# A change to a kernel

A Trainium2 kernel in Tile. Each change is traced through the code before it is run; then its result is given, and at the end why.

## The inputs

From the reference program:

~~~python
D_MODEL = 1024
BATCH = 1
SEQ = 256
DEPTH = 2
GRID_W = 64
CTX_LEN = 256
HEAD_DIM = 64
N_MIXERS = 4
GROUP_W = D_MODEL // N_MIXERS
HEADS = GROUP_W // HEAD_DIM
KV_HEADS_A = HEADS // 2
KV_HEADS_D = HEADS // 2
DIFF_DIM = HEAD_DIM // 2
WINDOW = 128
BLOCK_Q = 128
NA_ROWS = 8
NA_COLS = 16
ROPE_BASE = 10000.0
N_EXPERTS = 16
N_EXPERT_GROUPS = 4
EXPERTS_PER_GROUP = N_EXPERTS // N_EXPERT_GROUPS
TOP_K = 2
D_EXPERT = D_MODEL // 2
MOE_BLOCK = 256
ADA_CHUNKS = 6
EPS = 1e-6
NEG = -1e30
F32 = jnp.float32
COL_SIZES = (HEADS * HEAD_DIM, KV_HEADS_A * HEAD_DIM, KV_HEADS_A * HEAD_DIM,
             HEADS * HEAD_DIM, HEADS * HEAD_DIM, HEADS * HEAD_DIM,
             HEADS * 2 * DIFF_DIM, HEADS * 2 * DIFF_DIM, HEADS * HEAD_DIM,
             HEADS * HEAD_DIM, KV_HEADS_D * HEAD_DIM, KV_HEADS_D * HEAD_DIM)
D_IN = sum(COL_SIZES)
kernel_name = "hybrid_headgroup_diffusion_moe_trunk"
_drawn_inputs = setup_inputs
def setup_inputs(seed: int = 0) -> dict:
    key = jax.random.key(seed)
    ks = jax.random.split(key, 23)
    D = D_MODEL
    def nrm(k, shape, s):
        return jax.random.normal(k, shape, jnp.float32) * s
    def gain(k, shape):
        return 1.0 + 0.02 * jax.random.normal(k, shape, jnp.float32)
    return {
        "x": nrm(ks[0], (BATCH, SEQ, D), 1.0),
        "c": nrm(ks[1], (BATCH, D), 1.0),
        "ctx": nrm(ks[2], (BATCH, CTX_LEN, D), 1.0),
        "c_ctx": nrm(ks[3], (D,), 1.0),
        "ada_w": nrm(ks[4], (DEPTH, D, ADA_CHUNKS * D), 0.25 * D ** -0.5),
        "ada_b": nrm(ks[5], (DEPTH, ADA_CHUNKS * D), 0.02),
        "norm_mix_g": gain(ks[6], (DEPTH, D)),
        "norm_ffn_g": gain(ks[7], (DEPTH, D)),
        "w_in": nrm(ks[8], (DEPTH, D, D_IN), D ** -0.5),
        "qk_g_win": gain(ks[9], (DEPTH, 2, HEAD_DIM)),
        "qk_g_na": gain(ks[10], (DEPTH, 2, HEAD_DIM)),
        "qk_g_diff": gain(ks[11], (DEPTH, 2, DIFF_DIM)),
        "qk_g_gqa": gain(ks[12], (DEPTH, 2, HEAD_DIM)),
        "sink_win": nrm(ks[13], (DEPTH, HEADS), 0.5),
        "rpb_na": nrm(ks[14], (DEPTH, HEADS, 2 * NA_ROWS - 1, 2 * NA_COLS - 1), 0.1),
        "lambda_diff": nrm(ks[15], (DEPTH, 4, DIFF_DIM), 0.1),
        "out_gain": gain(ks[16], (DEPTH, D)),
        "w_out": nrm(ks[17], (DEPTH, D, D), D ** -0.5),
        "router_w": nrm(ks[18], (D, N_EXPERTS), D ** -0.5),
        "router_b": nrm(ks[19], (N_EXPERTS,), 0.01),
        "w_gate": nrm(ks[20], (DEPTH, N_EXPERTS, D, D_EXPERT), D ** -0.5),
        "w_up": nrm(ks[21], (DEPTH, N_EXPERTS, D, D_EXPERT), D ** -0.5),
        "w_down": nrm(ks[22], (DEPTH, N_EXPERTS, D_EXPERT, D), D_EXPERT ** -0.5),
    }
def setup_inputs(seed=0):
    import zlib
    import numpy as np
    out = dict(_drawn_inputs(seed))
    spreads = {}
    factors = {'norm_mix_g': 5.553,
     'norm_ffn_g': 3.436,
     'qk_g_win': 8.0,
     'qk_g_na': 8.0,
     'qk_g_diff': 8.0,
     'qk_g_gqa': 8.0,
     'sink_win': 8.0,
     'rpb_na': 6.792,
     'lambda_diff': 4.655,
     'out_gain': 8.0}
    for name, (base, spread) in spreads.items():
        noise = np.random.default_rng([zlib.crc32(name.encode()), seed]).standard_normal(out[name].shape)
        drawn = base * np.exp(spread * noise) if base else spread * noise
        out[name] = __import__('jax').numpy.asarray(drawn.astype(out[name].dtype))
    for name, factor in factors.items():
        out[name] = (out[name] * factor).astype(out[name].dtype)
    return out
~~~

## The kernel

This version passes the check below. Parts that the changes do not touch are left out, as marked.

~~~python
import math
from contextlib import ExitStack, nullcontext
import numpy as np
import concourse.bass as bass
import concourse.tile as tile
from concourse import mybir
from concourse.ap import dram_disjoint_views
from concourse.masks import make_identity
F32 = mybir.dt.float32
F32R = mybir.dt.float32r
F16 = mybir.dt.float16
BF16 = mybir.dt.bfloat16
I32 = mybir.dt.int32
AF = mybir.ActivationFunctionType
OP = mybir.AluOpType
AX = mybir.AxisListType
D = 1024
L = 2
SEQ = 256
CTX = 256
D_IN = 2560
NE = 16
FF = 512
EPS = 1e-6
NEG = -1e30
CAPS = (96, 64)
NA = 3
NC = (0, 5)
ND = 1
NB = ((4, 5, 7, 3, 6, 8, 2, 1, 0), (1, 3, 4, 0, 5, 2, 6, 7, 8))
PK = dict(c=(0, 16), nmg=(16, 16), og=(32, 16), rw=(48, 128), nfg=(176, 16), ab=(192, 16))
PKN = 208
RW = dict(g=(0, 2 * 448), sink=(896, 8), rb=(904, 16), lam=(920, 256))
RWN = 1176
CN = dict(rope=(0, 2 * 192), bm=(384, 64))
CNN = 448
GROUPS = ("C", "B", "A", "D")
CHUNKS = dict(A=("Aq", "Akv"), B=("Bq", "Bk", "Bv"), C=("Cq", "Ck", "Cv"), D=("Dq", "Dkv"))
ADAN = (0, 3, 5, 5, 4, 4, 5, 5, 4, 5)
CH = dict(Aq=0, Akv=256, Bq=512, Bk=768, Bv=1024, Cq=1280, Ck=1536, Cv=1792, Dq=2048, Dkv=2304)
YC = dict(A=0, B=2, C=4, D=6)
def body(tc, a, dbg=None):
    nc = tc.nc
    ctx = ExitStack()
    V, S, G, PE = nc.vector, nc.scalar, nc.gpsimd, nc.tensor
    def pool(name, bufs=1, space=None, stack=None, side=None):
        kw = {} if space is None else dict(space=space)
        if side is not None:
            kw["side"] = side
        return (stack or ctx).enter_context(tc.tile_pool(name=name, bufs=bufs, reuse_waits="tile", **kw))
# ... lines 51 to 53 left out
    ring_a = pool("ring")
    t4k = pool("t4k")
    ps = pool("ps", space=bass.MemoryType.PSUM)
    def psum(tag):
        return ps.tile([128, 512], F32, name=tag, bufs=dict(mm=2, ada=1, tr=2, S=2, o=1)[tag])
    def prefer(l, *by):
        return tc.high_priority(by[l])
    rots = dict()
    def psum_x(tag, l, n):
        if l == 0:
            return psum(tag)
        rots[tag] = rots.get(tag, 0) + 1
        return psum("ada" if rots[tag] % n == 0 else tag)
# ... lines 67 to 73 left out
    def add_ring(pl, tag, order):
        rings[tag] = pl
        for i in range(len(order)):
            pl.tile([128, 2048], F32, name=f"w{tag}{i}", bufs=1)
        slots_free.extend((tag, i) for i in order)
        pump()
    def add_tile(tag, t):
        fixed[tag, 0] = t
        slots_free.append((tag, 0))
        pump()
    def slot(x):
        return fixed[x] if x in fixed else rings[x[0]].tile([128, 2048], F32, name=f"w{x[0]}{x[1]}", bufs=1)
    def drop_ring(tag):
        assert all(x[0] != tag for x in used)
        slots_free[:] = [x for x in slots_free if x[0] != tag]
    def stream(out, in_):
        with tc.issue_after(state["dma"]) if state["dma"] is not None else nullcontext():
            state["dma"] = nc.sync.dma_start(out, in_).ins
# ... lines 92 to 104 left out
    def next_w(nm):
        if not issued:
            pump()
        n, tag, t = issued.pop(0)
        assert n == nm, (n, nm)
        used.append(tag)
        return t
    def done_w(n=1):
        for _ in range(n):
            slots_free.append(used.pop(0))
        pump()
    ada_q = []
    def jobs_ada(n):
        for _ in range(n):
            l, cg, k = ada_q.pop(0)
            jobs.append((f"ada{l}{cg}", 2048, a["ada_w"][l, 128 * k:128 * k + 128, 2048 * cg:2048 * cg + 2048]))
# ... lines 121 to 126 left out
    def job_in(l, nm):
        jobs.append((f"in{l}{nm}", 256, a["w_in"][l, :, CH[nm]:CH[nm] + 256]))
# ... lines 129 to 151 left out
    pk = const.tile([128, PKN], F32, name="pk")
    nc.scalar.dma_start(pk, a["pk"])
    tab = const.tile([128, 2048], F32, name="tab")
    rw, cn, tri = tab[:, 0:RWN], tab[:, RWN:RWN + CNN], tab[:, RWN + CNN:RWN + CNN + 256]
    def pkv(nm):
        o, n = PK[nm]
        return pk[:, o:o + n]
    def rwv(nm):
        o, n = RW[nm]
        return rw[:, o:o + n]
    scr2 = const.tile([128, 2, 8, 32], F32, name="sc")
    sc, rwp = scr2[:, 0], scr2[:, 1]
    V.memset(sc, 0.0)
    e1 = small.tile([128, 16], F32, name="c_e", bufs=1)
# ... lines 166 to 169 left out
    X = {}
    def load_X(p, src, ts, dma):
        xx = p.tile([128, len(ts), D], F32, name=f"x{ts[0]}")
        for i, t in enumerate(ts):
            X[t] = xx[:, i]
            dma(X[t], src[128 * t:128 * t + 128])
        return xx
    ident = const.tile([128, 128], F32, name="ident")
    make_identity(nc, ident)
    identr = const.tile([128, 128], F32R, name="identr")
    V.tensor_copy(identr, ident)
    sel4 = const.tile([128, 16], F32, name="sel4")
# ... lines 182 to 184 left out
    iot = const.tile([128, 128], F32, name="iot")
    G.iota(iot, pattern=[[1, 128]], base=0, channel_multiplier=0, allow_small_or_imprecise_dtypes=True)
    iot1 = const.tile([128, 128], F32, name="iot1")
    G.iota(iot1, pattern=[[1, 128]], base=1, channel_multiplier=0, allow_small_or_imprecise_dtypes=True)
    pcol = const.tile([128, 1], F32, name="pcol")
    G.iota(pcol, pattern=[[1, 1]], base=0, channel_multiplier=1, allow_small_or_imprecise_dtypes=True)
    mhalf = const.tile([128, 32], F32, name="mhalf")
    V.memset(mhalf, -0.5)
    def late_consts():
        C = {}
        C["upper"] = const.tile([128, 128], BF16, name="upper")
        V.tensor_scalar(C["upper"], iot, pcol, None, op0=OP.is_gt)
        C["ones_b"] = const.tile([128, 128], BF16, name="ones_b")
        V.memset(C["ones_b"], 1.0)
        C["ind2"] = const.tile([128, 2], F32, name="ind2")
# ... lines 200 to 202 left out
        C["sel"] = const.tile([128, 4, 128], F32, name="selm")
# ... lines 204 to 211 left out
        half = C["half"] = const.tile([128, 2], F32, name="half")
# ... lines 213 to 215 left out
        for nm, n, b in (("rep64", 64, 0), ("rep32", 32, 64)):
            C[nm] = const.tile([128, 128], F16, name=nm)
# ... lines 218 to 220 left out
        C["offs"] = const.tile([128, 2], F32, name="offs")
        V.memset(C["offs"][:, 0:1], 1024.0)
        V.memset(C["offs"][:, 1:2], 2048.0)
        C["tid"] = const.tile([128, 4, 2], F32, name="tid")
# ... lines 225 to 227 left out
        C["tok"] = const.tile([128, 2], F32, name="tok")
        for t in range(2):
            V.tensor_scalar(C["tok"][:, t:t + 1], pcol, 128.0 * t, None, op0=OP.add)
        C["tie"] = const.tile([128, 4, 4], F32, name="tie")
# ... lines 232 to 238 left out
    def rsqrt(out, x, d, c=1.0):
        V.tensor_scalar(x, x, 1.0 / (d * c * c), EPS / (c * c), op0=OP.mult, op1=OP.add)
        state["pow"] = G.tensor_tensor(out, x, mhalf[:x.shape[0], :x.shape[1]], op=OP.pow).ins
    modT = [const.tile([128, 2, 32], F32, name=f"modT{l}") for l in range(L)]
    amd = dram.tile([32, 512], F32, name="amd")
    acur = {}
    def ada_step(scr):
        l, cg, k = ada_run.pop(0)
        if k == 0:
            acur["p"] = psum("ada")
            ab = acur["b"] = scr.tile([128, 512], F32, name="abr")
# ... lines 250 to 272 left out
    def ada_block(j, scr):
# ... lines 274 to 281 left out
        ab = scr.tile([128, 512], F32, name="abk", bufs=2)
# ... lines 283 to 290 left out
    def mod_row(l, s, which):
        return ((l * 2 + (which - 2) // 2) * 2 + s) * 4 + 2 * (which % 2)
    def bcast(dst, l, s, which, dma=nc.scalar.dma_start):
        r0 = mod_row(l, s, which)
        dma(dst.rearrange("p (r n) -> p r n", r=2), amd[r0:r0 + 2].unsqueeze(0).to_broadcast([128, 2, 512]))
    T = {}
    lamt = const.tile([128, 4], F32, name="lamt")
    GA = dict(Aq=(0, 64), Ak=(64, 64), Dq=(128, 64), Dk=(192, 64), Cq=(256, 32), Ck=(288, 32), Bq=(320, 64), Bk=(384, 64))
    def gv(l, nm):
        o, n = GA[nm]
        return rw[:, 448 * l + o:448 * l + o + n]
# ... lines 302 to 316 left out
    def lambdas(l):
        lam_init = 0.8 - 0.6 * math.exp(-0.3 * l)
        lp = rwv("lam")[:, 128 * l:128 * l + 128].rearrange("p (a b n) -> p a b n", a=2, b=2)
        t = small.tile([128, 2, 32], F32, name="lm", bufs=1)
        V.tensor_mul(t, lp[:, :, 0], lp[:, :, 1])
        V.tensor_reduce(lamt[:, 0:2], t, axis=AX.X, op=OP.add)
        S.activation(lamt[:, 0:2], lamt[:, 0:2], AF.Exp)
        V.tensor_sub(lamt[:, 2:3], lamt[:, 0:1], lamt[:, 1:2])
        V.tensor_scalar(lamt[:, 3:4], lamt[:, 2:3], lam_init, -1.0, op0=OP.add, op1=OP.mult)
        return lam_init
    def stat(t, scr):
        ss = small.tile([128, 2], F32, name="ss")
        junk = scr.tile([128, 512], F32, name="z", bufs=2).bitcast(BF16)
        S.activation(junk, X[t], AF.Square, accum_out=ss[:, 0:1])
        rsqrt(ss[:, 1:2], ss[:, 0:1], D)
        return ss[:, 1:2]
    def make_hT(l, hTh, hTl, scr, ready):
        gs = small.tile([128, 2, 8], F32, name="gs", bufs=1)
        for s in range(2):
            xns = []
            for t in (2 * s, 2 * s + 1):
                ready(t)
                r = stat(t, scr)
                xn = scr.tile([128, D], F32, name="xn", bufs=4)
# ... lines 341 to 345 left out
            for kp in range(4):
                pt = psum("tr").rearrange("p (k t n) -> p k t n", k=2, t=2)
                f = scr.tile([128, 2, 256], F32, name="hfull", bufs=2)
# ... lines 349 to 359 left out
    SC = 0.125
    cnt = dict(ev=0, lo=0)
    def evac(out, in_, every=3):
        cnt["ev"] += 1
        if cnt["ev"] % every == 0:
            V.tensor_copy(out, in_)
        else:
            S.activation(out, in_, AF.Copy)
    def split_w(nm, pl, tag, bufs):
        w = next_w(nm)
        wp = []
        for q in range(4):
            x = pl.tile([128, 2, 2, 256], F32R, name=tag, bufs=bufs)
            r = w[:, 2 * q:2 * q + 2]
            S.activation(x[:, 0], r, AF.Copy)
            cnt["lo"] += 1
            (G if cnt["lo"] % 4 == 0 else V).tensor_sub(x[:, 1], r, x[:, 0].bitcast(F32))
            wp.append(x)
        done_w()
        return wp
    def products(acc, hT, wp, t, ks, first=True, last=True):
        hh, hl = hT
        c = slice(128 * t, 128 * t + 128)
        for k in ks:
            for i, (lh, rh) in enumerate(((hh, 0), (hl, 0), (hh, 1))):
                PE.matmul(acc, lhsT=lh[:, k, c], rhs=wp[k // 2][:, rh, k % 2], start=first and k == 0 and i == 0,
                          stop=last and k == 7 and i == 2)
    def begin(hT, scr, ws):
        hTh, hTl = hT
        gs = small.tile([128, 2, 8], F32, name="gs", bufs=1)
        xns = []
        def norm(t):
            r = stat(t, scr)
            xn = scr.tile([128, D], F32, name="xn", bufs=4)
            V.tensor_scalar(xn, X[t], r, None, op0=OP.mult)
            xns.append(xn)
# ... lines 396 to 399 left out
        for kp in range(4):
# ... lines 401 to 407 left out
            for s in range(2):
                pt = psum("tr").rearrange("p (k t n) -> p k t n", k=2, t=2)
                f = scr.tile([128, 2, 256], F32, name="hfull", bufs=2)
# ... lines 411 to 426 left out
    class Mixer:
        def __init__(self, l, need_ctx, lam_init):
            self.l, self.need_ctx, self.lam_init = l, need_ctx, lam_init
            self.Vt, self.q, self.k, self.yT = {}, {}, {}, {}
            self.nq = 512 if need_ctx else 256
            self.pending = []
# ... lines 433 to 451 left out
        def flush(self):
            while self.pending:
                self.pending.pop(0)()
        def heads(self, nm, g, nh, d, rope, isq, v=None):
            l, stg = self.l, self.stg
            tiles = list(range(4)) if (not isq or self.need_ctx) else [0, 1]
            W = nh * d
# ... lines 459 to 462 left out
            dst = [self.st.tile([128, 4, nq], F32R, name=tag, bufs=self.nst[tag]) for _ in range(units // 4)]
            def done(t, acc):
                u = stg.tile([128, 256], F32, name="u", bufs=6 if self.need_ctx else 4)[:, :W]
                S.activation(u, acc[:, :W], AF.Copy)
                sq = stg.tile([128, 256], F32, name="sq", bufs=2)[:, :W]
                S.activation(sq, acc[:, :W], AF.Square)
                ss = small.tile([128, 16], F32, name="hss", bufs=4)
# ... lines 470 to 474 left out
                with prefer(self.l, -150, -100):
                    u3 = u.rearrange("p (h d) -> p h d", d=d)
                    if rope and t < 2:
                        t2 = stg.tile([128, 256], F32, name="sq", bufs=2)[:, :W]
# ... lines 479 to 490 left out
                def later():
                    with prefer(self.l, -100, 0):
                        nb = units // 4
                        hb = nh // nb
                        for b in range(nb):
                            uh = u3[:, hb * b:hb * b + hb]
                            sk = stg.tile([128, 4, 128], F32R, name="sk", bufs=3)
# ... lines 498 to 520 left out
        def chunks(self, key):
# ... lines 522 to 525 left out
            v = self.st.tile([128, 4, 256], F32, name="v", bufs=2)
# ... lines 527 to 533 left out
        def scores(self, key, unit_q, units_k, t, k0):
            s = psum("S")
            n = len(units_k)
            for i, uk in enumerate(units_k):
                PE.matmul(s[:, k0:512], lhsT=self.q[key][unit_q // 4][:, unit_q % 4, 128 * t:128 * t + 128],
                          rhs=self.k[key][uk // 4][:, uk % 4, k0:512], start=i == 0, stop=i == n - 1)
            return s
        def put_PT(self, p, k0, PT, cols):
            n = (512 - k0) // 128
            pt = psum("tr").rearrange("p (q n) -> p q n", n=128)
            for i in range(n):
                PE.transpose(pt[:, i], p[:, k0 + 128 * i:k0 + 128 * i + 128], ident)
            evac(PT[:, 0:n, cols:cols + 128], pt[:, :n])
        def soft(self, s, t, k0, key, h, z, scale=-1.0):
            nm = small.tile([128, 4], F32, name="nm")
# ... lines 549 to 552 left out
            if key == "B" and lat:
                bb = self.sm.tile([128, 256], F32, name="bb", bufs=3 if self.need_ctx else 2)
# ... lines 555 to 568 left out
            p = self.sm.tile([128, 512], F32, name="p", bufs=4)
# ... lines 570 to 574 left out
        def attend(self, key, st):
# ... lines 576 to 581 left out
            Z = small.tile([128, 8], F32, name="Z", bufs=2)
            sq = self.sm.tile([128, 512], F32, name="sqo", bufs=1)
            oT = self.sm.tile([128, 512], F32, name="oT", bufs=1)
            for j in range(2):
                PTs = [self.sm.tile([128, 4, 256], F32, name="PT", bufs=self.nPT) for _ in range(2)]
                for tt in range(2):
                    for c in range(2):
# ... lines 589 to 595 left out
                        else:
                            cs = -(32 ** -0.5)
                            p = self.soft(self.scores(key, 2 * h, [2 * h], t, k0), t, k0, key, h, z, cs)
                            lr = small.tile([128, 2], F32, name="lr")
# ... lines 600 to 617 left out
            zr = small.tile([128, 8], F32, name="zr", bufs=2)
            V.reciprocal(zr, Z)
            n2 = small.tile([128, 8], F32, name="n2", bufs=2)
# ... lines 621 to 623 left out
            r = small.tile([128, 8], F32, name="go", bufs=2)
# ... lines 625 to 634 left out
            fs = small.tile([8, 128], F32, name="fs", bufs=2)
# ... lines 636 to 640 left out
            if key not in self.yT:
                n = 0 if self.need_ctx else GROUPS.index(key) % 2
                if n == 0:
                    self.yt = t4k.tile([128, 2, 2, 256], F32, name="t4k", bufs=4)
# ... lines 645 to 650 left out
        def out_pass(self, keys, w, ts, gate, scr, eng):
            for t in ts:
                for h in range(2):
# ... lines 654 to 658 left out
                    z = scr.tile([128, 512], F32, name="z", bufs=2)
# ... lines 660 to 663 left out
    h2d = [dram.tile([512 - 256 * l, D], F32, name=f"h2d{l}") for l in range(L)]
    yd = [dram.tile([1024 - 512 * l, D], F32, name=f"yd{l}") for l in range(L)]
    x1d = dram.tile([256, D], F32, name="x1d")
    EQ = (nc.gpsimd, nc.gpsimd)
    class Moe:
        def __init__(self, l, tiles, pers, scr):
            self.l, self.tiles, self.scr = l, tiles, scr
            nt = self.nt = len(tiles)
            CAP = self.CAP = CAPS[l]
            self.posm = pers.tile([128, nt, NE], F32, name="posm")
            self.mx = pers.tile([128, 2], F32, name="mx")
            self.mxi = pers.tile([1, 1], I32, name="mxi")
            self.persistent(pers)
            self.score = scr.tile([128, nt, 16], F32, name="score")
            ns = nt // 2
            self.gs = pers.tile([128, ns, 8], F32, name="gs")
            self.rwm, self.cb = [], scr.tile([128, ns, 16], F32, name="cb")
            for s in range(ns):
                V.scalar_tensor_tensor(self.gs[:, s], modT[l][:, s, 24:32], 1.0, pkv("nfg")[:, 8 * l:8 * l + 8],
                                       op0=OP.add, op1=OP.mult)
                rwm = scr.tile([128, 8, 32], F32, name=f"rwm{s}")
# ... lines 685 to 690 left out
                cc = scr.tile([16, 128], F32, name="cc")
# ... lines 692 to 695 left out
        def persistent(self, pers):
            nt, CAP = self.nt, self.CAP
            self.wts = pers.tile([128, nt, 2], F32, name="wts")
            self.idx_g = pers.tile([CAP, NE], I32, name="idxg")
            self.idx64 = pers.tile([128, NE], I32, name="idx64")
            self.idx32 = pers.tile([128, NE], I32, name="idx32") if CAP > 64 else None
            self.idv = pers.tile([128, nt, NE, 2], F16, name="idv")
            self.isl = pers.tile([128, 2, 2, NE], F32, name="isl")
# ... lines 704 to 706 left out
            nfg = scr.tile([128, D], F32, name="h2", bufs=3)
            nc.scalar.dma_start(nfg, bass.AP(tensor=a["norm_ffn_g"].tensor, offset=a["norm_ffn_g"].offset + l * D,
                                             ap=[[0, 128], [1, D]]))
            for s in range(2):
                gb = self.gb[s] = scr.tile([128, D], F32, name=f"gb{s}")
                sb = self.sb[s] = scr.tile([128, D], F32, name=f"sb{s}")
# ... lines 713 to 715 left out
        def keep(self, i, t, r):
            h2 = self.scr.tile([128, D], F32, name="h2", bufs=3)
            nc.scalar.activation(h2, X[t], AF.Copy, scale=r)
            G.tensor_tensor(h2, h2, self.gb[t // 2], op=OP.mult)
            G.tensor_tensor(h2, h2, self.sb[t // 2], op=OP.add)
            nc.sync.dma_start(h2d[self.l][128 * i:128 * i + 128], h2)
        def token_tile(self, t):
# ... lines 723 to 725 left out
            xT = scr.tile([128, 8, 128], F32, name="h2T", bufs=1)
# ... lines 727 to 736 left out
            lg = scr.tile([128, 128], F32, name="lg", bufs=2)
# ... lines 738 to 743 left out
        def route(self):
# ... lines 745 to 750 left out
            sel = scr.tile([128, nt, 16], F32, name="sel")
            V.tensor_add(sel, score, rwv("rb").unsqueeze(1).to_broadcast([128, nt, 16]))
            def rank(src, g, nm):
                d = scr.tile([128, 512], F32, name="z", bufs=2)[:, :nt * g * 16].rearrange("p (n i j) -> p n i j", i=4, j=4)
                V.tensor_sub(d, src.unsqueeze(2).to_broadcast([128, nt * g, 4, 4]),
                             src.unsqueeze(3).to_broadcast([128, nt * g, 4, 4]))
                V.tensor_tensor(d, d, C["tie"].unsqueeze(1).to_broadcast([128, nt * g, 4, 4]), op=OP.is_gt)
                rk = scr.tile([128, nt * g, 4], F32, name="r" + nm)
                V.tensor_reduce(rk, d, axis=AX.X, op=OP.add)
                return rk
# ... lines 761 to 763 left out
            gsc = scr.tile([128, nt * 4], F32, name="gsc")
# ... lines 765 to 768 left out
            Mb = scr.tile([128, nt, 16], BF16, name="Mb")
            M = scr.tile([128, nt, 16], F32, name="M")
            oh = scr.tile([128, 2, nt, 16], F32, name="oh")
# ... lines 772 to 787 left out
        def tables(self, oh, M, pp):
# ... lines 789 to 793 left out
            wv = scr.tile([128, 2, nt, 16], F32, name="wv")
            w2 = scr.tile([128, 2, nt], F32, name="w2")
            wsum = scr.tile([128, nt], F32, name="wsum")
            def rest():
                V.tensor_mul(wv, oh, score.unsqueeze(1).to_broadcast([128, 2, nt, 16]))
                V.tensor_reduce(w2, wv, axis=AX.X, op=OP.add)
                V.tensor_add(wsum, w2[:, 0], w2[:, 1])
                V.reciprocal(wsum, wsum)
                V.tensor_mul(self.wts.rearrange("p t k -> p k t"), w2, wsum.unsqueeze(1).to_broadcast([128, 2, nt]))
                V.tensor_reduce(self.mx[:, 0:1], pp[:, n16:n16 + 16], axis=AX.X, op=OP.max)
                V.tensor_copy(self.mxi, self.mx[0:1, 0:1])
            self.rest = rest
        def slot_batch(self, e0, n):
# ... lines 807 to 813 left out
            dd = scr.tile([128, 8], F16, name="dd", bufs=2)
# ... lines 815 to 824 left out
        def start(self):
            self.slot_batch(0, 2)
            self.gsl = []
            for i in range(2):
                gt = t4k.tile([128, D], F32, name="t4k", bufs=4)
                G.memset(gt, 0.0)
                self.gsl.append(gt)
                self.gather(gt[:self.CAP], self.idx_g[:, i:i + 1])
        def slots(self, n, pos_ap, idv_ap, p_i, scr):
            nt = self.nt
            for i in range(nt):
                o_ = scr.tile([128, 128], F16, name="ohs", bufs=4)
                V.tensor_scalar(o_[:, :n], iot1[:, :n], pos_ap(i), None, op0=OP.is_equal)
                PE.matmul(p_i, lhsT=o_[:, :n], rhs=idv_ap(i), start=i == 0, stop=i == nt - 1)
        def gather(self, gt, ix):
            G.indirect_dma_start(out=gt, out_offset=None, in_=h2d[self.l][:, :],
                                 in_offset=bass.IndirectOffsetOnAxis(ap=ix, axis=0),
                                 bounds_check=128 * self.nt - 1, oob_is_err=False)
        def scatter(self, ix, y, parts, view=None):
            yo, n = (yd[self.l] if view is None else self.ydv[view]), 256 * self.nt
            if view is not None and view >= 2 * NE - 2:
                yo, n = yo[:768], 768
            state["sc"] = G.indirect_dma_start(out=yo.rearrange("r (h n) -> (r h) n", h=parts),
                                 out_offset=bass.IndirectOffsetOnAxis(ap=ix, axis=0),
                                 in_=y, in_offset=None, bounds_check=n * parts - 1, oob_is_err=False).ins
        def to_xT(self, gt, n):
            xT = self.p2.tile([128, 8, 128], F32, name="xT", bufs=2)[:, :, :n]
            for hk in range(2):
                pt = psum("tr").rearrange("p (q n) -> p q n", n=128)
                for k in range(4):
                    PE.transpose(pt[:, k, :n], gt[:n, 512 * hk + 128 * k:512 * hk + 128 * k + 128], ident[:n, :n])
                evac(xT[:, 4 * hk:4 * hk + 4], pt[:, :, :n], every=2)
            return xT
        def tokens(self, e):
            xT = self.to_xT(self.gsl[e % 2], self.CAP)
            if e == 0:
                self.slot_batch(2, 2)
            if e + 2 < NE:
                self.gather(self.gsl[e % 2][:self.CAP], self.idx_g[:, e + 2:e + 3])
            return xT
        def first(self, e, between=None):
            l, CAP = self.l, self.CAP
            xT = self.xt.pop(e)
            pa = psum("mm")
            pb = psum(("ada", "o")[e % 2]) if CAP > 64 else None
            for hk in range(2):
                w = [next_w(f"e{l}"), next_w(f"e{l}")]
                for k in range(4):
                    for c in range(2):
                        PE.matmul(pa[64 * c:64 * c + 64], lhsT=xT[:, 4 * hk + k, 0:64], rhs=w[c][:, k],
                                  start=hk == 0 and k == 0, stop=hk == 1 and k == 3)
                if CAP > 64:
                    for k in range(4):
                        for c in range(4):
                            PE.matmul(pb[32 * c:32 * c + 32, 0:256], lhsT=xT[:, 4 * hk + k, 64:96],
                                      rhs=w[c // 2][:, k, 256 * (c % 2):256 * (c % 2) + 256],
                                      start=hk == 0 and k == 0, stop=hk == 1 and k == 3)
                done_w(2)
                if hk == 0 and between is not None:
                    between()
            return pa, pb
        def tk(self):
            t = t4k.tile([128, D], F32, name="t4k", bufs=4)
            self.sg2 = t[64:128, 0:256]
            return t[0:64, 0:512], t[0:64, 512:1024]
        def wide(self):
            t = t4k.tile([128, D], F32, name="t4k", bufs=4)
            return t[:, 0:512], t[:, 512:1024]
        def hidden(self, pa, pb):
            p2 = self.p2
            sg, h = self.tk()
            S.activation(sg, pa[0:64], AF.Silu)
            V.tensor_mul(h, sg, pa[64:128])
            pt = psum("tr").rearrange("p (q n) -> p q n", n=64)
            n = 4
            for k in range(4):
                PE.transpose(pt[:, k], h[:, 128 * k:128 * k + 128], ident[0:64, 0:64])
            if pb is not None:
                h2 = p2.tile([64, 256], F32, name="hh2", bufs=2)
                S.activation(self.sg2, pb[0:64, 0:256], AF.Silu)
                V.tensor_mul(h2, self.sg2, pb[64:128, 0:256])
                for k in range(2):
                    PE.transpose(pt[:, 4 + k], h2[:, 128 * k:128 * k + 128], ident[0:64, 0:64])
                n = 6
            hT = p2.tile([128, 8 if self.CAP > 64 else 4, 64], F32, name="hT", bufs=2 if self.CAP > 64 else 1)
            S.activation(hT[:, :n], pt[:, :n], AF.Copy)
            self.hT = hT
# ... lines 912 to 931 left out
        def gates(self, e):
            g = self.p2.tile([128, 768], F32, name="gsel", bufs=2)
            for i, h in ((0, slice(0, 512)), (1, slice(512, 768)))[:2 if self.CAP > 64 else 1]:
                S.activation(g[:, h], self.g5[1][:, h], AF.Copy, scale=self.isl[:, i, 1, e:e + 1])
                V.scalar_tensor_tensor(g[:, h], self.g5[0][:, h], self.isl[:, i, 0, e:e + 1], g[:, h],
                                       op0=OP.mult, op1=OP.add)
            return g
        def store(self, e, py, py2):
            p2 = self.p2
            g = self.gates(e)
            y = p2.tile([128, 512], F32, name="y", bufs=2)
            V.tensor_mul(y, py, g[:, 0:512])
            self.scatter(self.idx64[:, e:e + 1], y, 2, 2 * e)
            if py2 is not None:
                y2 = p2.tile([128, 256], F32, name="y2", bufs=2)
                state["y"] = V.tensor_mul(y2, py2[:, 0:256], g[:, 512:768]).ins
                self.scatter(self.idx32[:, e:e + 1], y2, 4, 2 * e + 1)
        def experts(self, p2):
            self.p2, self.xt = p2, {}
            self.start()
            self.fetch(0)
            p = self.first(0, lambda: self.fetch(1))
            for e in range(NE):
                if e % 4 == 0 and e + 4 < NE:
                    self.slot_batch(e + 4, 4)
                q = self.next(e, p)
                self.second(e)
                if e == NE - 1:
                    self.early = {t: t4k.tile([128, D], F32, name="t4k", bufs=4) for t in range(2)}
                    for t in range(2):
                        with tc.issue_after(state["sc"]):
                            EQ[t].dma_start(self.early[t], self.rows(t, 0))
                p = q
        def fetch(self, e):
            if e < NE:
                self.xt[e] = self.tokens(e)
        def next(self, e, p):
            def between():
                self.hidden(*p)
                self.fetch(e + 2)
            if e + 1 < NE:
                return self.first(e + 1, between)
            self.hidden(*p)
        def overflow(self):
            l, nt, CAP, p2 = self.l, self.nt, self.CAP, self.p2
            state["dma"] = None
            v = nc.values_load(self.mxi[:1, :1], min_val=0, max_val=512)
            with tc.If(v > CAP):
                ecol = p2.tile([128, 1], F32, name="ecol")
                V.memset(ecol, 0.0)
                with tc.For_i(0, NE, 1) as ei:
                    eq = p2.tile([128, 16], F32, name="eq")
                    V.tensor_scalar(eq, iot[:, 0:16], ecol, None, op0=OP.is_equal)
                    V.tensor_scalar(ecol, ecol, 1.0, None, op0=OP.add)
                    pe_ = p2.tile([128, nt, 16], F32, name="pe_")
                    eqb = eq.unsqueeze(1).to_broadcast([128, nt, 16])
                    V.tensor_mul(pe_, self.posm, eqb)
                    pos = p2.tile([128, nt], F32, name="pos")
                    V.tensor_reduce(pos, pe_, axis=AX.X, op=OP.add)
                    idc = p2.tile([128, nt, 2], F16, name="idc")
                    for k in range(2):
                        V.tensor_mul(pe_, self.idv[:, :, :, k], eqb)
                        idf = p2.tile([128, nt], F32, name="idf")
                        V.tensor_reduce(idf, pe_, axis=AX.X, op=OP.add)
                        V.tensor_copy(idc[:, :, k], idf)
                    for b in range(-(-(128 * nt - CAP) // 128)):
                        posb = p2.tile([128, nt], F32, name="posb")
                        V.tensor_scalar(posb, pos, -float(CAP + 128 * b), None, op0=OP.add)
                        pi = psum("o")
                        self.slots(128, lambda i: posb[:, i:i + 1], lambda i: idc[:, i], pi[:, 0:2], p2)
                        ix = p2.tile([128, 2], I32, name="ix")
                        V.tensor_add(ix, pi[:, 0:2], C["offs"])
                        self.gather(self.gsl[0], ix[:, 0:1])
                        y = self.general(ei, self.to_xT(self.gsl[0], 128))
                        for c in range(2):
                            h = slice(512 * c, 512 * c + 512)
                            z = p2.tile([128, 512], F32, name="y", bufs=2)
                            for s, op in enumerate((OP.is_ge, OP.is_lt)):
                                ms = p2.tile([128, 1], F32, name="ms")
                                V.tensor_scalar(ms, ix[:, 1:2], 512.0, None, op0=op)
                                g = p2.tile([128, 512], F32, name="wk", bufs=2)
                                r = mod_row(l, s, 5) + c
                                nc.sync.dma_start(g, amd[r:r + 1].to_broadcast([128, 512]))
                                if s:
                                    V.scalar_tensor_tensor(z, g, ms, z, op0=OP.mult, op1=OP.add)
                                else:
                                    V.tensor_scalar(z, g, ms, None, op0=OP.mult)
                            V.tensor_mul(y[:, h], y[:, h], z)
                        self.scatter(ix[:, 1:2], y, 1)
        def general(self, ei, xT):
            l, p2 = self.l, self.p2
            pgs = []
            for nm in ("w_gate", "w_up"):
                pg = psum("mm")
                for k in range(8):
                    wk = p2.tile([128, 1, 512], F32, name="wk", bufs=2)
                    nc.sync.dma_start(wk, a[nm][l, bass.ds(ei, 1), 128 * k:128 * k + 128].rearrange("e p n -> p e n"))
                    PE.matmul(pg, lhsT=xT[:, k], rhs=wk[:, 0], start=k == 0, stop=k == 7)
                pgs.append(pg)
            sg, h = self.wide()
            S.activation(sg, pgs[0], AF.Silu)
            V.tensor_mul(h, sg, pgs[1])
            pt = psum("tr").rearrange("p (q n) -> p q n", n=128)
            for k in range(4):
                PE.transpose(pt[:, k], h[:, 128 * k:128 * k + 128], ident)
            hT = p2.tile([128, 4, 128], F32, name="hT", bufs=2)
            S.activation(hT, pt, AF.Copy)
            y = p2.tile([128, D], F32, name="yo")
            for hf in range(2):
                py = psum("S")
                for f in range(4):
                    wk = p2.tile([128, 1, 512], F32, name="wk", bufs=2)
                    nc.sync.dma_start(wk, a["w_down"][l, bass.ds(ei, 1), 128 * f:128 * f + 128,
                                                      512 * hf:512 * hf + 512].rearrange("e p n -> p e n"))
                    PE.matmul(py, lhsT=hT[:, f], rhs=wk[:, 0], start=f == 0, stop=f == 3)
                V.tensor_copy(y[:, 512 * hf:512 * hf + 512], py)
            return y
        def rows(self, t, k):
            r = 512 * (1 - t // 2) + 256 * (1 - k) + 128 * (t % 2)
            return yd[self.l][r:r + 128]
        def combine(self, t, scr):
# ... lines 1053 to 1055 left out
            for k in range(2):
                if k not in yy:
                    yy[k] = scr.tile([128, D], F32, name="yy", bufs=6)
# ... lines 1059 to 1064 left out
    class MoeOnChip(Moe):
        def persistent(self, pers):
            self.tw = pers.tile([128, self.nt, NE, 2], F32, name="tw")
            self.ms = pers.tile([128, self.nt, NE], F32, name="ms")
            self.cnt = pers.tile([128, NE], F32, name="cnt")
            self.wsum = pers.tile([128, self.nt], F32, name="wsum")
            self.h2s = {}
        def keep(self, i, t, r):
            hi, lo = self.h2s[i] = [t4k.tile([128, D], F32R, name="t4k", bufs=4) for _ in range(2)]
            S.activation(hi, X[t], AF.Copy, scale=r)
            if i == 0:
                V.scalar_tensor_tensor(lo, X[t], r, hi.bitcast(F32), op0=OP.mult, op1=OP.subtract)
                return
            for c in range(2):
                h = slice(512 * c, 512 * c + 512)
                z = self.scr.tile([128, 512], F32, name="zn", bufs=2)
                G.tensor_scalar(z, X[t][:, h], r, None, op0=OP.mult)
                G.tensor_sub(lo[:, h], z, hi[:, h].bitcast(F32))
        def modulated(self, xT, px, d):
            sc, sh = self.gs[:, 0, d:d + 1], modT[self.l][:, 0, 16 + d:17 + d]
            if d % 2:
                V.tensor_scalar(xT, px, sc, sh, op0=OP.mult, op1=OP.add)
            else:
                S.activation(xT, px, AF.Identity, bias=sh, scale=sc)
# ... lines 1089 to 1096 left out
            def rest():
                V.tensor_reduce(wsum, ms, axis=AX.X, op=OP.add)
                V.reciprocal(wsum, wsum)
                V.tensor_mul(tw[:, :, :, 1], ms, wsum.unsqueeze(2).to_broadcast([128, nt, 16]))
                V.tensor_reduce(self.mx[:, 0:1], self.cnt, axis=AX.X, op=OP.max)
                V.tensor_copy(self.mxi, self.mx[0:1, 0:1])
            self.rest = rest
        def batch(self, e0):
            p2, nt, n = self.p2, self.nt, 4
            OH = []
            for t in range(nt):
                o = p2.tile([128, n, 2, 64], F32R, name=f"OH{t}")
# ... lines 1109 to 1112 left out
            xT = p2.tile([128, 8, 64 * n], F32, name="xTb")
# ... lines 1114 to 1126 left out
        def weights(self, e0):
            p2, nt, n, OH = self.p2, self.nt, 4, self.OH
            pw = psum("S")
            for e in range(n):
                for t in range(nt):
                    PE.matmul(pw[:, 8 * e:8 * e + 2], lhsT=OH[t][:, e].rearrange("p c x -> p (c x)").bitcast(F32),
                              rhs=self.tw[:, t, e0 + e], start=t == 0, stop=t == nt - 1)
            sw = p2.tile([128, n, 3], F32, name="sw", bufs=2)
            V.tensor_copy(sw[:, :, 0:2], pw[:, 0:8 * n].rearrange("p (e x) -> p e x", x=8)[:, :, 0:2])
            V.tensor_scalar(sw[:, :, 2:3], sw[:, :, 0:1], -128.0, None, op0=OP.add)
            for e in range(n):
                self.sw[e0 + e] = sw[:, e]
        def fetch(self, e):
            pass
        def tk(self):
            return self.sgh[64:128], self.sgh[0:64]
        def wide(self):
            t = self.p2.tile([128, D], F32, name="sgh")
            return t[:, 0:512], t[:, 512:1024]
        def store(self, e, py, py2):
            p2, nt = self.p2, self.nt
            sw = self.sw[e]
            oT = p2.tile([128, nt, 128], F32R, name="oTb")
# ... lines 1150 to 1152 left out
            ys = p2.tile([128, 2, 512], F32R, name="ys")
# ... lines 1154 to 1158 left out
            def add():
                for t in range(nt):
                    for c in range(2):
                        PE.matmul(self.acc[t, c], lhsT=oT[:, t], rhs=ys[:, c], start=False, stop=e == NE - 1)
            self.todo.append(add)
        def experts(self, p2):
            self.p2, self.xt = p2, {}
            self.sw, self.todo = {}, []
            self.sgh, self.y = scr2.rearrange("p a k n -> p (a k n)"), C["sel"].rearrange("p a n -> p (a n)")
            self.batch(0)
            p = self.first(0)
            tags = ["ada", "o", "S", "tr"]
            self.acc = {(t, c): psum(tags[2 * t + c]) for t in range(2) for c in range(2)}
            with tc.issue_after(self.last):
                for (t, c), acc in self.acc.items():
                    PE.matmul(acc, lhsT=ident, rhs=X[t][:, 512 * c:512 * c + 512], start=True, stop=False)
            self.rest()
            self.weights(0)
            add_tile("x", xx.rearrange("p t n -> p (t n)"))
            for e in range(NE):
                q = self.next(e, p)
                if e % 4 == 2 and e + 2 < NE:
                    self.batch(e + 2)
                while self.todo and q:
                    self.todo.pop(0)()
                self.second(e)
                if e % 4 == 2 and e + 2 < NE:
                    self.weights(e + 2)
                p = q
            while self.todo:
                self.todo.pop(0)()
        def finish(self, p2):
            self.p2 = p2
            x = slot([y for y in slots_free if y[0] == "a"][0])
            for t in range(self.nt):
                X[t] = x[:, D * t:D * t + D]
                for c in range(2):
# ... lines 1196 to 1198 left out
                    else:
                        S.activation(X[t][:, h], self.acc[t, c], AF.Copy)
            self.overflow()
            for t in range(self.nt):
                (nc.sync, nc.scalar)[t].dma_start(a["out"][128 * t:128 * t + 128], X[t])
        def overflow(self):
            nt, CAP, p2 = self.nt, self.CAP, self.p2
            state["dma"] = None
            v = nc.values_load(self.mxi[:1, :1], min_val=0, max_val=512)
            with tc.If(v > CAP):
                ecol = p2.tile([128, 1], F32, name="ecol")
                V.memset(ecol, 0.0)
                with tc.For_i(0, NE, 1) as ei:
                    eq = p2.tile([128, 16], F32, name="eq")
                    V.tensor_scalar(eq, iot[:, 0:16], ecol, None, op0=OP.is_equal)
                    V.tensor_scalar(ecol, ecol, 1.0, None, op0=OP.add)
                    eqb = eq.unsqueeze(1).to_broadcast([128, nt, 16])
                    pe_ = p2.tile([128, nt, 16], F32, name="pe_")
                    pos = p2.tile([128, nt, 2], F32, name="pos")
                    for k, src in enumerate((self.posm, self.tw[:, :, :, 1])):
                        V.tensor_mul(pe_, src, eqb)
                        V.tensor_reduce(pos[:, :, k], pe_, axis=AX.X, op=OP.add)
                    for b in range(-(-(128 * nt - CAP) // 128)):
                        posb = p2.tile([128, nt], F32, name="posb")
                        V.tensor_scalar(posb, pos[:, :, 0], -float(CAP + 128 * b), None, op0=OP.add)
                        OH = []
                        for t in range(nt):
                            o = p2.tile([128, 128], F32, name=f"OH{t}")
                            V.tensor_scalar(o, iot1, posb[:, t:t + 1], None, op0=OP.is_equal)
                            OH.append(o)
                        xT = p2.tile([128, 8, 128], F32, name="xTb")
                        for d in range(8):
                            px = psum("mm")[:, 0:128]
                            for i in range(2 * nt):
                                PE.matmul(px, lhsT=self.h2s[i % nt][i // nt][:, 128 * d:128 * d + 128].bitcast(F32),
                                          rhs=OH[i % nt], start=i == 0, stop=i == 2 * nt - 1)
                            self.modulated(xT[:, d], px, d)
                        y = self.general(ei, xT)
                        for t in range(nt):
                            V.tensor_scalar(OH[t], OH[t], pos[:, t, 1:2], None, op0=OP.mult)
                            pt = psum("mm")[:, 0:128]
                            PE.transpose(pt, OH[t], ident)
                            ot = p2.tile([128, 128], F32, name="oTb", bufs=2)
                            V.tensor_copy(ot, pt)
                            for c in range(2):
                                h = slice(512 * c, 512 * c + 512)
                                pz = psum("mm")
                                PE.matmul(pz, lhsT=ot, rhs=y[:, h], start=True, stop=True)
                                z = p2.tile([128, 512], F32, name="y", bufs=2)
                                g = p2.tile([128, 512], F32, name="y", bufs=2)
                                r = mod_row(self.l, 0, 5) + c
                                nc.sync.dma_start(g, amd[r:r + 1].to_broadcast([128, 512]))
                                V.tensor_mul(z, pz, g)
                                V.tensor_add(X[t][:, h], X[t][:, h], z)
# ... lines 1253 to 1255 left out
    C = {}
    for l in range(L):
        need_ctx = l < L - 1
        tiles = list(range(4)) if need_ctx else [0, 1]
        P, Q = sides[l], sides[1 - l]
        stP, stQ = ExitStack(), ExitStack()
        T["ropes"] = pool(f"rt{l}", stack=stP, side=P).tile([128, 2, 2, 320], F32, name="ropes")
        ap_ = pool(f"ada{l}", stack=stP, side=P)
        hp = pool(f"hT{l}", stack=stP, side=P)
        hT = [hp.tile([128, 8, 512], F32R, name=f"hT{i}") for i in range(2)]
        ws = pool(f"ws{l}", stack=stP, side=P)
        stg = pool(f"stg{l}", stack=stP, side=P)
        with ExitStack() as st4:
# ... lines 1269 to 1273 left out
            else:
                make_hT(l, *hT, hs, lambda t: moe.combine(t, fin))
        if l == 0:
            C.update(late_consts())
# ... lines 1278 to 1307 left out
        for s in range(len(tiles) // 2):
            gate[s] = scr.tile([128, D], F32, name=f"gate{s}") if need_ctx else t4k.tile([128, D], F32, name="t4k", bufs=4)
            bcast(gate[s], l, s, 2, dma)
        add_ring(ring_c, "c", range(NC[l]))
        moe = (Moe if l < L - 1 else MoeOnChip)(l, tiles, pers, scr)
        for st in range(2 if need_ctx else 1):
            m.attend(g, st)
# ... lines 1315 to 1318 left out
        for _ in m.out_pass(GROUPS[:-1], w, tiles, gate, scr, G):
# ... lines 1320 to 1322 left out
        for t in m.out_pass((g,), w, tiles, gate, scr, V):
            moe.token_tile(t)
        done_w()
        moe.route()
        if l < L - 1:
            moe.rest()
        stR.close()
        if l == L - 1:
            add_tile("t", tab)
        stM = ExitStack()
        p2 = pool(f"moe{l}", stack=stM, side=P)
        if l < L - 1:
            moe.g5 = {}
            for s in range(len(tiles) // 2):
                g = moe.g5[s] = p2.tile([128, 768], F32, name=f"g5{s}")
                r = mod_row(l, s, 5)
                for c in range(4):
                    if c < 2:
                        nc.sync.dma_start(g[64 * c:64 * c + 64, 0:512], amd[r + c:r + c + 1].to_broadcast([64, 512]))
                    nc.sync.dma_start(g[32 * c:32 * c + 32, 512:768],
                                        amd[r + c // 2:r + c // 2 + 1, 256 * (c % 2):256 * (c % 2) + 256].to_broadcast([32, 256]))
        else:
            moe.gate = p2.tile([128, 512], F32, name="gh")
            for c in range(2):
                r = mod_row(l, 0, 5) + c
                nc.scalar.dma_start(moe.gate[64 * c:64 * c + 64], amd[r:r + 1].to_broadcast([64, 512]))
        with ExitStack() as stE:
            moe.experts(pool(f"moee{l}", stack=stE, side=P))
            if l < L - 1:
                moe.overflow()
        drop_ring("c")
        drop_ring("b")
        stB.close()
        if l == L - 1:
            moe.finish(pool("ov", side=Q))
        if l < L - 1:
            fin = pool(f"fin{l}", stack=stM, side=P)
    stM.close()
    stX.close()
    ctx.close()
def _rope_tables():
    p = np.arange(256)
    row, col = (p // 64).astype(np.float32), (p % 64).astype(np.float32)
    def table(h):
        half = h // 2
        inv = (np.float32(10000.0) ** (-np.arange(half, dtype=np.float32) / np.float32(half))).astype(np.float32)
        cs, sn = [], []
        for pos in (row, col):
            ang = (pos[:, None] * inv).astype(np.float32).astype(np.float64)
            c, s = np.cos(ang), np.sin(ang)
            cs += [c, c]
            sn += [-s, s]
        return np.concatenate(cs + sn, axis=1).astype(np.float32)
    t64, t32 = table(32), table(16)
    return np.concatenate([t64, t32], axis=1)
def _constants():
    cn = np.zeros((128, CNN), np.float32)
    r = _rope_tables()
    cn[:, 0:192], cn[:, 192:384] = r[:128], r[128:]
    qc = np.arange(128) % 64
    cs = np.clip(qc - 8, 0, 48)
    kc = np.arange(64)
    ok = (kc[None] >= cs[:, None]) & (kc[None] < cs[:, None] + 16)
    cn[:, 384:448] = np.where(ok, 0.0, 1e30)
    return cn
# ... lines 1388 to 1392 left out
    def put(nm, v):
        pk[:, PK[nm][0]:PK[nm][0] + v.shape[1]] = v
# ... lines 1395 to 1428 left out
def _perm():
    idx = []
    for c in range(8):
        base = (c // 2) * 256
        j = c % 2
        for p in range(128):
            hh, d = p // 64, p % 64
            h = 2 * hh + j if c // 2 in (0, 3) else 2 * j + hh
            idx.append(base + 64 * h + d)
    return np.array(idx)
_NAMES = ["xc", "pk", "rows", "cn", "rpbt", "ada_w", "ada_b", "w_in", "w_out", "norm_ffn_g", "w_gate", "w_up", "w_down"]
def kernel(**inputs):
# ... lines 1441 to 1446 left out
    for name in _NAMES:
        arr = lay[name]
        arrays[f"in_{name}_dram"] = arr
        args[name] = nc.dram_tensor(f"in_{name}_dram", arr.shape, mybir.dt.from_np(arr.dtype), kind="ExternalInput").ap()
    args["out"] = nc.dram_tensor("out_0_dram", (SEQ, D), F32, kind="ExternalOutput").ap()
# ... lines 1452 to 1456 left out
~~~

## The check

Each version is built for the chip and then run in the instruction-level simulator with its race detector on. The run must end, and the outputs must be finite and agree with the reference within bounds. A version can fail by a data race, a semaphore race, a deadlock, NaN or inf, wrong values, a read of memory that it has not written, or a refusal by the build. The simulator fills memory that was never written with NaN and refuses most reads of bytes that still belong to an earlier tile. Tile gives a tile its slot at its first write; tiles of one tag take their slots in the order in which the code first writes them, while other ready work may be reordered; a deadlock over slots is found when the kernel is built.

## Change 1, to the kernel above

~~~diff
--- before.py
+++ after.py
@@ -888,7 +888,7 @@
             self.sg2 = t[64:128, 0:256]
             return t[0:64, 0:512], t[0:64, 512:1024]
         def wide(self):
-            t = t4k.tile([128, D], F32, name="t4k", bufs=4)
+            t = self.ow
             return t[:, 0:512], t[:, 512:1024]
         def hidden(self, pa, pb):
             p2 = self.p2
@@ -949,6 +949,7 @@
         def experts(self, p2):
             self.p2, self.xt = p2, {}
             self.start()
+            self.overflow()
             self.fetch(0)
             p = self.first(0, lambda: self.fetch(1))
             for e in range(NE):
@@ -975,6 +976,7 @@
         def overflow(self):
             l, nt, CAP, p2 = self.l, self.nt, self.CAP, self.p2
             state["dma"] = None
+            gt, self.ow = (t4k.tile([128, D], F32, name="t4k", bufs=4) for _ in range(2))
             v = nc.values_load(self.mxi[:1, :1], min_val=0, max_val=512)
             with tc.If(v > CAP):
                 ecol = p2.tile([128, 1], F32, name="ecol")
@@ -1001,8 +1003,9 @@
                         self.slots(128, lambda i: posb[:, i:i + 1], lambda i: idc[:, i], pi[:, 0:2], p2)
                         ix = p2.tile([128, 2], I32, name="ix")
                         V.tensor_add(ix, pi[:, 0:2], C["offs"])
-                        self.gather(self.gsl[0], ix[:, 0:1])
-                        y = self.general(ei, self.to_xT(self.gsl[0], 128))
+                        G.memset(gt, 0.0)
+                        self.gather(gt, ix[:, 0:1])
+                        y = self.general(ei, self.to_xT(gt, 128))
                         for c in range(2):
                             h = slice(512 * c, 512 * c + 512)
                             z = p2.tile([128, 512], F32, name="y", bufs=2)
@@ -1348,8 +1351,6 @@
                 nc.scalar.dma_start(moe.gate[64 * c:64 * c + 64], amd[r:r + 1].to_broadcast([64, 512]))
         with ExitStack() as stE:
             moe.experts(pool(f"moee{l}", stack=stE, side=P))
-            if l < L - 1:
-                moe.overflow()
         drop_ring("c")
         drop_ring("b")
         stB.close()
~~~

### Trace

1. Hunks in order.
 - `wide` of `Moe` returns views of `self.ow` in place of a new `t4k` tile.
 - `experts` of `Moe` calls `self.overflow()` after `self.start()` and before `self.fetch(0)`.
 - `overflow` of `Moe` requests two `t4k` tiles, `gt` and `self.ow`, before `values_load`.
 - In the loop, `G.memset(gt, 0.0)` and a gather into `gt` replace the gather into `self.gsl[0]`.
 - The call after `experts` is removed.

2. Which classes are affected? `MoeOnChip` defines its own `wide`, `experts` and `overflow`, so layer 1 never reads `self.ow`. In layer 0 `self.ow` is bound at the top of `overflow`, and `general`, the only printed caller of `wide`, runs inside it. The name exists before use.

3. Are the inputs of `overflow` ready this early? `self.mxi` is written by `rest()`, and `moe.rest()` is called for l=0 right after `moe.route()`. `posm` and `idv` belong to routing, whose lines are partly left out, but `start()` already consumes routing tables through `slot_batch(0, 2)`. `C["offs"]` has two printed memsets. `h2d` is already gathered from by `start()`. `amd` rows were read for `g5` before `experts`. `self.p2` is set on the first line. Nothing read here comes from the expert loop.

4. Can the four `t4k` slots run out? The layer-0 `yt` tiles are read no later than `out_pass`, before the pool `moe0` opens. `start()` writes `gsl[0]` and `gsl[1]`: two slots. `gt` takes the third at its memset and `ow` the fourth at `S.activation(sg, pgs[0], AF.Silu)`. The first `tk()` comes in `hidden(0)`, after the last access of `gt` and `ow`, so it can take one of their slots. For e=7 the picture is gsl, gsl, and two rotating `tk` tiles. At e=15 both gsl tiles have had their last transpose and the two `early` tiles fit. No cycle arises.

5. `gt` and `ow` are requested outside the `If` but first written inside the loop. A slot is bound at the first write, and no accessor exists outside the body, so this amounts to a request inside it. In one trip, b runs over (512-96)/128 = 3.25, hence 4 unrolled passes. Each pass does memset, gather, transposes of `gt`, then Silu and multiply into `ow`, then transposes of `h`. Tile sees each as an access to the same tile and orders the next memset behind the transposes.

6. Is all of `gt` written before `to_xT(gt, 128)` reads 128 rows? The memset covers [128, 1024]; a skipped out-of-bounds index leaves zeros. GpSimd writes SBUF only, so the operand is legal.

7. PSUM: `overflow` uses "o", "mm", "tr" and "S". `pa` and `pb` of `first(0)` are requested afterwards. "mm" has two buffers; `general` holds two at once, both released after the Silu and multiply. No accumulation group of `first` spans the conditional. The internals of `slot_batch` are left out.

8. Weight stream: `state["dma"] = None` now falls before the first `next_w`. Streams already issued lie before the conditional; the next `pump()` comes from `done_w(2)` in `first(0)` and starts a new chain. Removing the later reset only keeps the chain going into layer 1, with edges in program order. `issued` and `used` are not touched by `overflow`, so no tag is lost.

9. DRAM `yd`: the overflow scatter writes `yd[0]` whole; expert scatters write `ydv[2 * e]` and `ydv[2 * e + 1]`. The construction of the views is left out. Overflow positions and positions up to CAP are different token choices, so their rows differ even if both run. The `early` reads cover rows 768 to 1023; they now come after the overflow scatter in program order, where the old placement had them before it. `state["sc"]` may hold an instruction inside the loop, but `store(15)` should replace it before `early` uses it; `second`, which leads there, is left out.

10. Does losing the conditional between layers drop a wait? What follows is `drop_ring`, pool closings, `fin` and `combine`. `drop_ring` asserts that no "c" or "b" entry is still in `used`, and every pair taken is returned. Pools carry `reuse_waits="tile"`, so reused bytes wait on the old tiles; reads of `yd` follow its tracked writes.

11. Weighing: no fault was established. The riskiest access is the gather into the new `gt` and its 128-row read, closed by `G.memset(gt, 0.0)`. Next is slot pressure on `t4k`, closed by the count of four. The remaining doubt is Tile's handling of tiles first written inside the conditional. The forecast is a pass.

Verdict before the run: it passes the check (chance of passing: 77 in 100).

### Result

The version passed the check.

## Why change 1 passed

A near version deadlocked:

~~~text
DeadlockException: Deadlock detected!
Tile wb5_5421 (needed by I-5422, InstDMACopy from kernel.py::91) is waiting for a slot of tag 'wb5' (without tag= or offset=, a tile's tag is its name) of pool 'ringb0' (bufs=1); all of that tag's slots are held by wb5_4265.
Tile t4k_4755 (needed by I-4707, BassTileConditionalBlock from kernel.py::980) is waiting for a slot of tag 't4k' (without tag= or offset=, a tile's tag is its name) of pool 't4k' (bufs=4); only 2 of that tag's slots are held (by t4k_4683, t4k_4688), but this control-flow block can't start until as many are free as its body uses.
[cut]
~~~

From that version to this one:

~~~diff
--- before.py
+++ after.py
@@ -889,5 +889,5 @@
             return t[0:64, 0:512], t[0:64, 512:1024]
         def wide(self):
-            t = t4k.tile([128, D], F32, name="t4k", bufs=4)
+            t = self.ow
             return t[:, 0:512], t[:, 512:1024]
         def hidden(self, pa, pb):
@@ -977,4 +977,5 @@
             l, nt, CAP, p2 = self.l, self.nt, self.CAP, self.p2
             state["dma"] = None
+            gt, self.ow = (t4k.tile([128, D], F32, name="t4k", bufs=4) for _ in range(2))
             v = nc.values_load(self.mxi[:1, :1], min_val=0, max_val=512)
             with tc.If(v > CAP):
@@ -1003,5 +1004,4 @@
                         ix = p2.tile([128, 2], I32, name="ix")
                         V.tensor_add(ix, pi[:, 0:2], C["offs"])
-                        gt = t4k.tile([128, D], F32, name="t4k", bufs=4)
                         G.memset(gt, 0.0)
                         self.gather(gt, ix[:, 0:1])
~~~

Slots of tag `t4k` are the weak place. `start()` fills two of the four with `gsl`, and these stay held until `tokens` has transposed them for the last time, in `fetch` calls that all come after the conditional. So only two can be free when the block starts. The line `gt, self.ow = (t4k.tile(...) for _ in range(2))` names one pair, requested before `tc.If` and reused by all four unrolled passes. With `wide` returning `self.ow`, the block never needs a third slot: 2 + 2 = 4.

The near version requested a fresh `gt` and a fresh `wide` tile in every pass, eight requests in the body. Its message gives the rule: the block "can't start until as many are free as its body uses", with only two held (`t4k_4683`, `t4k_4688`, likely the `gsl` pair). It therefore wanted at least three; the exact number is not printed. The `wb5` wait is likely a consequence: its holder is consumed by expert work behind the block.

The earlier kernel gathered into `gsl[0]`, requested only `wide` in the body, and ran the block after the expert loop, when `gsl` needed no further expert reads.

On a chip. No chip run of this version is shown, and a pass in the simulator leaves that open.

The trace in hindsight. The forecast was right. Step 4 decided it: two `gsl` slots plus `gt` and `ow` make four.

Step 4 lets `gt` and `ow` take their slots one by one at their first writes; the message shows that the block waits before it starts until as many are free as its body uses. Step 5's "this amounts to a request inside it" is not tested by the two runs, which differ in the number of tiles, eight against two, as well as in the place of the request. Step 11's "closed by the count of four" holds only because one fixed pair serves all four passes, which the step does not say. Step 11 also ranked the gather above slot pressure.

The recounted 3.25 to four passes and rows 768 to 1023 hold. The result settles the doubt about tiles first written inside the conditional only as far as the build goes. Steps 3, 7 and 9 rested partly on left-out lines of routing, `slot_batch`, the `ydv` views and `second`.

To carry over. When a Tile conditional is moved to where outer tiles of the same tag are still awaiting later reads, count the slots its whole unrolled body may use against those left free, and check whether its tiles are requested once outside or afresh in each pass.
